# A change to a kernel

A Trainium2 kernel in raw Bass. Each change is traced through the code before it is run; then its result is given, and at the end why.

## The inputs

From the reference program:

~~~python
D_MODEL = 1024
BATCH = 1
SEQ = 512
DEPTH = 2
GRID_W = 64
CTX_LEN = 256
N_EVEN = (DEPTH + 1) // 2
N_ODD = DEPTH // 2
RMS_EPS = 1e-6
POOL_WIDTH = D_MODEL // 2
POOL_WINDOWS = (2, 4, 8, 16)
POOL_GROUP = POOL_WIDTH // len(POOL_WINDOWS)
HG_WIDTH = D_MODEL // 2
HG_HEAD_DIM = 128
HG_HEADS = HG_WIDTH // HG_HEAD_DIM
HG_CHUNK = 64
AB_IN = POOL_WIDTH + 5 * HG_WIDTH
AB_MIX = POOL_WIDTH + HG_WIDTH
ATT_HEAD_DIM = 128
ATT_HEADS = D_MODEL // ATT_HEAD_DIM
ATT_KV_HEADS = 2
ATT_GROUP = ATT_HEADS // ATT_KV_HEADS
ATT_IN = (ATT_HEADS + 2 * ATT_KV_HEADS) * ATT_HEAD_DIM
Q_BLOCK = 128
ROPE_THETA = 10000.0
FFN_HIDDEN = ((8 * D_MODEL + 3 * 256 - 1) // (3 * 256)) * 256
F32 = jnp.float32
N_A_LAYERS = DEPTH // 2
N_B_LAYERS = DEPTH - N_A_LAYERS
GATED_NORM_EPS = 1e-5
SSM_EXPAND = 2
SSM_D_INNER = SSM_EXPAND * D_MODEL
SSM_HEAD_DIM = 64
SSM_N_HEADS = SSM_D_INNER // SSM_HEAD_DIM
SSM_N_GROUPS = 8
SSM_D_STATE = 128
SSM_CONV = 4
SSM_CHUNK = 128
FFN_DIM = 2816
def setup_inputs(seed=0):
    out = dict(first_inputs(seed))
    for name, value in second_inputs(seed + 1).items():
        if name != "x":
            out[name + "_2"] = value
    return out
def setup_inputs(seed=0):
    import zlib
    import numpy as np
    out = dict(_drawn_inputs(seed))
    spreads = {}
    factors = {'norm_g': 2.796,
     'hg_lower': 8.0,
     'hg_onorm_g': 8.0,
     'att_qnorm_g': 8.0,
     'att_knorm_g': 8.0,
     'a_norm_2': 4.427,
     'ssm_conv_b_2': 4.906,
     'ssm_d_2': 200.0,
     'ssm_norm_2': 6.759,
     'kv_norm_2': 8.0,
     'b_norm_2': 8.0,
     'ffn_norm_2': 6.104}
    for name, (base, spread) in spreads.items():
        noise = np.random.default_rng([zlib.crc32(name.encode()), seed]).standard_normal(out[name].shape)
        drawn = base * np.exp(spread * noise) if base else spread * noise
        out[name] = __import__('jax').numpy.asarray(drawn.astype(out[name].dtype))
    for name, factor in factors.items():
        out[name] = (out[name] * factor).astype(out[name].dtype)
    return out
~~~

## The kernel

This version passes the check below. Parts that the changes do not touch are left out, as marked.

~~~python
import numpy as np
import concourse.bass as bass
from concourse import mybir
from contextlib import ExitStack
P = 128
D = 1024
ND = D // P
TL, TC = 512, 256
TA = TL + TC
HID = 2816
NH = HID // P
EPS = 1e-6
GEPS = 1e-5
RAW, SPL = 4, 2
KC = 11
NBANK = 4
# ... lines 17 to 21 left out
NG = 8
NSH = 32
SCALE = float(P) ** -0.5
NEG = -1e30
VEC = {}
# ... lines 27 to 33 left out
CST = {}
# ... lines 35 to 37 left out
    CST[_name] = (_n, _w)
# ... lines 39 to 42 left out
def upto(taken, n, seed=0):
    return taken[0], taken[1] + n + seed
class Counts:
    def __init__(self, make):
        self.make, self.sems, self.at = make, {}, {}
# ... lines 48 to 53 left out
def build(nc, xT, ctxT, cvec, vecs, cst, ada0n, ada0, ada1, w_ab_in, w_ab_out, w_pool, w_f0u, w_f0d, w_att_in, w_att_out,
          w_f1u, w_f1d, w_ssm, w_dt, w_ssm_out, w_kv, w_q, w_o, w_f2u, w_f2d, w_f3u, w_f3d, out):
    f32, f32r = mybir.dt.float32, mybir.dt.float32r
    ALU, ACT, AX = mybir.AluOpType, mybir.ActivationFunctionType, mybir.AxisListType
    ctx = ExitStack()
    with ctx:
# ... lines 60 to 62 left out
        def at(name, shape, off, dt=f32):
# ... lines 64 to 69 left out
        K = 1024
# ... lines 71 to 82 left out
        ident = seq("ident", [P, P])
# ... lines 84 to 87 left out
        small = seq("small", [P, 64])
# ... lines 89 to 92 left out
        two = [ctx.enter_context(nc.psum_tensor(f"two{i}", [P, 1024], f32)) for i in range(4)]
        ps = [two[i // 2][:, 512 * (i % 2):512 * (i % 2) + 512] for i in range(8)]
# ... lines 95 to 100 left out
        def arena(name, shape, off, dt=f32):
            return at(name, shape, A0 + off, dt)
# ... lines 103 to 112 left out
        cnt = Counts(lambda n: ctx.enter_context(nc.semaphore(n)))
# ... lines 114 to 119 left out
        phase_in = cnt.take("phase_in", 0)[0]
# ... lines 121 to 133 left out
        def sig(eng, ins, taken, n=1):
            sent[taken] = sent.get(taken, 0) + n
            ins.then_inc(taken[0], n)
            eng.wait_ge(*upto(taken, sent[taken]))
# ... lines 138 to 140 left out
            def __init__(self):
                phases.append(self)
            def sp(self, sp): pass
            def pool(self, pool): pass
            def act(self, act): pass
            def dve(self, dve): pass
            def pe(self, pe): pass
        def loaded(n_dmas):
            progress["phase_in"] += n_dmas
            return 16 * progress["phase_in"]
# ... lines 151 to 154 left out
            def sp(self, sp, i, j): pass
            def act_first(self, act): pass
            def dve_first(self, dve): pass
            def act(self, act, i, q): pass
            def dve(self, dve, i, q): pass
# ... lines 160 to 397 left out
            def dve(self, dve):
                for t in range(ND):
                    self.tail.dve(self, dve, t)
                    self.side.dve(dve, t, 0)
                self.tail.dve_end(dve)
        class SquareSum:
            def __init__(self, t=TL, acc=None, bufs=None, bank=6, name="sq", between=()):
                self.n, self.bank, self.between = t, bank, between
                self.acc, self.bufs = wk[0] if acc is None else acc, wk[2:4] if bufs is None else bufs
                self.sq_ready, self.sq_added, self.sq_summed = cnt.take(f"{name}_ready", ND), cnt.take(f"{name}_added", ND - 2), cnt.take(f"{name}_summed", 1)
                self.done = upto(self.sq_summed, 1)
# ... lines 409 to 412 left out
            def act(self, act, t, src):
                if t >= 3:
                    act.wait_ge(*upto(self.sq_added, t - 2))
                nc.scalar.activation(self.buf(t), src, ACT.Square, scale=1.0 / 32).then_inc(self.sq_ready[0], 1)
            def dve(self, dve, t):
                j = t - 1
                if 1 <= j:
                    dve.wait_ge(*upto(self.sq_ready, j + 1))
                    sig(nc.vector, nc.vector.tensor_tensor(self.buf(0), self.buf(0), self.buf(j), ALU.add), self.sq_added)
# ... lines 422 to 430 left out
            def __init__(self):
                self.sum = SquareSum()
                self.rstd_ready = cnt.take("rstd_ready", 1)
                self.done = upto(self.rstd_ready, 1)
            def dve(self, g, dve, t):
                self.sum.dve(dve, t)
                dve.wait_ge(*g.tile_done(t))
                nc.vector.tensor_tensor(x[:, t], x[:, t], g.out(t), ALU.add).then_inc(mm_free, 1)
            def act(self, g, act, t):
                if t == 0:
                    nc.scalar.preload_act_table_set(LN_EXP)
                act.wait_ge(*g.tile_read(t))
                self.sum.act(act, t, x[:, t])
# ... lines 444 to 521 left out
            def dve(self, g, dve, t):
                self.sum.dve(dve, t)
# ... lines 524 to 532 left out
            def __init__(self, gain, next_gain):
                super().__init__(gain)
                self.next_gain = next_gain
                self.hi, self.lo = cnt.take("h_hi_ready", ND), cnt.take("h_lo_ready", ND)
# ... lines 537 to 573 left out
            def __init__(self, gain):
                super().__init__(gain)
                self.csum = SquareSum(TC, csq[2], csq, 7, "csq")
                self.c_rstd = cnt.take("c_rstd", 1)
# ... lines 578 to 585 left out
            def dve(self, g, dve, t):
                self.sum.dve(dve, t)
                self.csum.dve(dve, t)
# ... lines 589 to 596 left out
            def __init__(self, dst, t, r=None):
                self.dst, self.t, self.sum = dst, t, SquareSum(t)
                self.r = (rstd if r is None else r)[:, 0:t]
                self.rstd_ready = cnt.take("rstd_ready", 1)
                self.done = upto(self.rstd_ready, 1)
# ... lines 602 to 607 left out
            def dve(self, g, dve, t):
                self.sum.dve(dve, t)
# ... lines 610 to 670 left out
            def act(self, act):
                for k in range(self.nt):
                    act.wait_ge(self.scaled[0], self.scaled[1] + k + 1)
                    bias = self.shift(k) if self.shift else 0.0
                    sig(nc.scalar, nc.scalar.activation(self.hi(k), wk[k % 2][:, 0:self.t], ACT.Identity, bias=bias), self.hi_ready)
        class Residual(Phase):
            def __init__(self, xt, yt, nt, t, gain, rms, gate=None):
                super().__init__()
                self.x, self.y, self.nt, self.t, self.gain, self.rms, self.gate = xt, yt, nt, t, gain, rms, gate
                self.scaled, self.added = cnt.take("y_scaled", nt), cnt.take("x_added", nt)
# ... lines 681 to 699 left out
            def __init__(self, name, off):
                self.raw = [arena(f"{name}_raw{i}", [P, D], off + 4 * K * i) for i in range(2)]
                self.c = arena(f"{name}_c", [P, 2, D], off + 8 * K)
                self.junk = [arena(f"{name}_junk{i}", [P, D], off + (16 + 4 * i) * K) for i in range(2)]
        class AdaC(Phase):
            def __init__(self, bufs, gate):
                super().__init__()
                self.bufs, self.gate = bufs, gate
                self.c_in, self.c_ready = cnt.take("c_in", 32), cnt.take("c_ready", 1)
            def sp(self, sp):
                if self.gate:
                    sp.wait_ge(*self.gate)
                for v in range(2):
                    sp.dma_start(self.bufs.c[:, v], cvec[v:v + 1, :].to_broadcast([P, D])).then_inc(self.c_in[0], 16)
            def act(self, act):
                act.wait_ge(*upto(self.c_in, 32))
                sig(nc.scalar, nc.scalar.activation(self.bufs.c[:, :], self.bufs.c[:, :], ACT.Silu), self.c_ready)
            def dve(self, dve):
                dve.wait_ge(*upto(self.c_ready, 1))
        class AdaRows:
            def __init__(self, w, layer, bufs):
                self.w, self.layer, self.bufs, self.m0, self.col = w, layer, bufs, 32 * layer, 16 - 16 * layer
# ... lines 722 to 731 left out
            def __init__(self, rows, first, per, until):
                self.rows, self.first, self.per, self.until = rows, first, per, until
            def sp(self, sp, i, a, j):
                pair = RAW * i + j - 3
                if 0 <= pair < RAW * self.until:
                    for q in range(2):
                        self.rows.load(sp, self.first + 2 * pair + q, q)
            def dve(self, dve, i, a, part=0, parts=1):
                if a < self.until:
                    for q in range(part * self.per // parts, (part + 1) * self.per // parts):
                        self.rows.chunk(dve, self.first + self.per * i + q, (self.rows.m0 + self.first) // 2 + (self.per // 2) * i + q // 2, q % 2)
# ... lines 743 to 804 left out
            def __init__(self, gain, shift):
                self.gain, self.shift = gain, shift
                self.sq, self.sum, self.c_rstd = cnt.take("c_sq", 1), cnt.take("c_sum", 1), cnt.take("c_rstd", 1)
                self.scaled, self.hi, self.lo = cnt.take("c_norm", ND), cnt.take("c_hi_ready", ND), cnt.take("c_lo_ready", ND)
                self.done = upto(self.lo, ND)
# ... lines 810 to 1006 left out
        class AdaEnd(Phase):
            def __init__(self, layer, a, b, gates, gate):
                super().__init__()
                self.layer, self.a, self.b, self.gates, self.gate = layer, a, b, gates, gate
                self.ready = cnt.take("mods_ready", 1)
                self.done = upto(self.ready, 1)
            def dve(self, dve):
# ... lines 1014 to 1017 left out
                for v in range(2):
                    for q in self.gates:
                        m = (8, 16, 32, 40)[q]
                        ng = V("norm_g", 32 * l + 8 * q, 8)
# ... lines 1022 to 1027 left out
        LAT, CTX = slice(TC, TA), slice(0, TC)
        lbv, omlv = small[:, 8:16], small[:, 16:24]
        f_ready = cnt.take("hg_f", 2 * HEADS)
        def z_evac_act(g, act, i, a):
# ... lines 1032 to 1034 left out
            for n in range(4):
# ... lines 1036 to 1039 left out
                if a >= 2 and n >= 2:
                    back, head = n - 2, a - 2
# ... lines 1042 to 1050 left out
            def __init__(self):
                super().__init__()
                self.val = loaded(2)
                self.diff, self.lb = cnt.take("lb_diff", 1), cnt.take("lb_ready", 1)
# ... lines 1055 to 1059 left out
            def dve(self, dve):
                sig(nc.vector, nc.vector.tensor_tensor(small[:, 24:32], V("hg_lower", 0, 8), V("hg_lower", 8, 8), ALU.subtract), self.diff)
                dve.wait_ge(self.lb[0], self.lb[1] + 1)
                vstep(nc.vector.tensor_scalar(omlv, lbv, -1.0, 1.0, ALU.mult, ALU.add))
            def act(self, act):
                act.wait_ge(self.diff[0], self.diff[1] + 1)
                sig(nc.scalar, nc.scalar.activation(lbv, small[:, 24:32], ACT.Sigmoid), self.lb)
        class Windows:
            def __init__(self, edges):
                self.edges = edges
                self.ready = cnt.take("pool_y", 4)
# ... lines 1071 to 1105 left out
        class Hgrn(Phase):
# ... lines 1107 to 1156 left out
            def sp(self, sp):
                sp.wait_ge(*upto(self.windows.ready, 4))
                sp.dma_start(p_w[:, :, :], w_pool).then_inc(phase_in, 16)
            def pe(self, pe):
                pe.wait_ge(*self.gate)
                def open_slot(*use):
                    at_ = self.uses.index(use)
# ... lines 1164 to 1179 left out
                def turned(dst, src, n):
                    for c in range(n):
                        last = nc.tensor.transpose(dst[:, c], src[:, c * CH:(c + 1) * CH], ident[:])
                    last.then_inc(self.in_ps[0], 1)
# ... lines 1184 to 1258 left out
            def act(self, act):
                def keys(h):
# ... lines 1261 to 1309 left out
            def dve(self, dve):
# ... lines 1311 to 1335 left out
                def mask(h, l):
# ... lines 1337 to 1393 left out
        def y_evac(dst, cdst=None):
# ... lines 1395 to 1404 left out
        class Swiglu:
            def __init__(self, t, hi_buf, lo_buf):
                self.t, self.hi_buf, self.lo_buf = t, hi_buf, lo_buf
                self.silu, self.gated, self.hi = cnt.take("silu_ready", NH), cnt.take("swiglu_gated", NH), cnt.take("hid_hi_ready", NH)
# ... lines 1409 to 1421 left out
            def dve(self, g, dve, i, a):
                for q in range(2):
                    val = g.out(2 * q + 1)
# ... lines 1425 to 1437 left out
        class Rope(Phase):
# ... lines 1439 to 1446 left out
            def sp(self, sp):
                sp.wait_ge(*self.gate)
                for name, dst in (("cos", r_cos), ("sin", r_sin), ("rot", r_rot)):
                    a, w = CST[f"{name}{self.which}"]
                    sp.dma_start(dst[:], cst[:, a:a + w]).then_inc(phase_in, 16)
# ... lines 1452 to 1464 left out
            def pe(self, pe):
                pe.wait_ge(*self.gate)
                pe.wait_ge(phase_in, self.val)
# ... lines 1468 to 1481 left out
            def dve(self, dve):
                dve.wait_ge(*self.gate)
                dve.wait_ge(phase_in, self.val)
# ... lines 1485 to 1499 left out
        class RopeTables(Phase):
            def __init__(self, gate):
                super().__init__()
                self.gate, self.val = gate, loaded(2)
            def sp(self, sp):
                sp.wait_ge(*self.gate)
                for name, dst in (("cos2", r2_cos), ("sin2", r2_sin)):
                    a, w = CST[name]
                    sp.dma_start(dst[:], cst[0:32, a:a + w]).then_inc(phase_in, 16)
        class RopeEvac:
            def __init__(self, dst, tiles, classes, val, total, tail):
                self.classes = classes
                self.dst, self.tiles, self.val = dst, tiles, val
                self.scaled, self.tail = cnt.take("scaled", total), tail
                self.swapped, self.turned, self.roped = cnt.take("rope_swapped", tiles), cnt.take("rope_parts", 2 * tiles), cnt.take("roped", tiles)
            def act(self, g, act, i, a):
                for n in range(4):
# ... lines 1517 to 1524 left out
                    nc.scalar.copy(dst, src).then_inc(mm_free, 1)
            def dve(self, g, dve, i, a):
                if a == 0:
                    dve.wait_ge(phase_in, self.val)
                    dve.wait_ge(*self.tail.done)
                for n in range(4):
# ... lines 1531 to 1534 left out
                    if 4 * a + n < self.tiles:
# ... lines 1536 to 1539 left out
                        nc.vector.tensor_tensor(v, v, r2_cos[:], ALU.mult).then_inc(self.turned[0], 1)
                        nc.vector.tensor_tensor(t, w, r2_sin[:], ALU.mult).then_inc(self.turned[0], 1)
                        dve.wait_ge(self.turned[0], self.turned[1] + 2 * m + 2)
                        nc.vector.tensor_tensor(v, v, t, ALU.add).then_inc(self.roped[0], 1)
        class NextGain(Side):
            def __init__(self, gain):
                self.gain, self.free = gain, cnt.take("h_free", ND - 1)
                self.scaled, self.hi, self.lo = cnt.take("x_scaled", ND), cnt.take("h_hi_ready", ND), cnt.take("h_lo_ready", ND)
# ... lines 1548 to 1550 left out
            def act(self, act, i, n):
                if (i, n) != (2, 3):
                    return
                for k in range(ND):
# ... lines 1555 to 1559 left out
                    nc.scalar.copy(h_hi[:, k], ps[4 + k % 2][:]).then_inc(self.hi[0], 1)
            def dve(self, dve, i, n):
                if (i, n) != (2, 3):
                    return
                for k in range(ND):
                    dve.wait_ge(*upto(self.hi, k + 1))
                    nc.vector.tensor_tensor(h_lo[:, k], ps[4 + k % 2][:], h_hi[:, k].bitcast(f32), ALU.subtract).then_inc(self.lo[0], 1)
        class Tokens(Phase):
            def __init__(self, pairs, gate):
                super().__init__()
                self.groups = [pairs[i:i + 4] for i in range(0, len(pairs), 4)]
                self.gate = gate
                self.turned, self.copied = cnt.take("turned", len(self.groups)), cnt.take("turned_copied", len(self.groups))
                self.done = upto(self.copied, len(self.groups))
            def pe(self, pe):
                pe.wait_ge(*self.gate)
                for i, g in enumerate(self.groups):
                    if i >= 2:
                        pe.wait_ge(*upto(self.copied, i - 1))
                    for j, (src, _) in enumerate(g):
                        last = nc.tensor.transpose(ps[6 + i % 2][:, j * P:(j + 1) * P], src, ident[:])
                    last.then_inc(self.turned[0], 1)
            def act(self, act):
                for i, g in enumerate(self.groups):
                    act.wait_ge(*upto(self.turned, i + 1))
# ... lines 1585 to 1705 stand in the diff
        o2_hi = [arena(f"o2_hi{h}", [P, TL], (56 + 2 * h) * K, f32r) for h in range(8)]
        o2_lo = [arena(f"o2_lo{h}", [P, TL], (72 + 2 * h) * K, f32r) for h in range(8)]
        d_band, d_mask = arena("d_band", [P, 1024], 116 * K), arena("d_mask", [P, 256], 120 * K)
        band_r, mask2_r = arena("band_r", [P, 1024], 116 * K, f32r), arena("mask2_r", [P, 256], 120 * K, f32r)
        d_p = [arena(f"d_p{i}", [P, 1024], 4 * K * i) for i in range(4)]
        d_pt = [arena(f"d_pt{i}", [P, 8, P], (16 + 4 * i) * K) for i in range(2)]
        d_far = [arena(f"d_far{i}", [P, TL], (24 + 2 * i) * K) for i in range(2)]
        d_out = [arena(f"d_out{i}", [P, TL], (28 + 2 * i) * K) for i in range(2)]
        d_w = arena("d_w", [P, TL], 122 * K)
        d_col = arena("d_col", [P, 4, 6, 4], 124 * K)
        ident_r = at("ident_r", [P, P], made["mods0"][0], f32r)
        class Dilated(Phase):
            def __init__(self, gate, early):
                super().__init__()
                self.gate, self.early, self.val = gate, early, loaded(2)
                n, u = 8, 16
                self.masks = cnt.take("lc_hi", 2)
                self.qk, self.row_max, self.neg_max = cnt.take("qk_in_ps", u), cnt.take("row_max", u), cnt.take("neg_max", u)
                self.p_exp, self.p_ln, self.lse = cnt.take("p_exp", u), cnt.take("hg_k_read", u), cnt.take("lc_norm", u)
                self.p_inv, self.p_normed = cnt.take("p_inv", u), cnt.take("p_normed", u)
                self.pt, self.pt_copied, self.pv = cnt.take("pt_in_ps", 2 * u), cnt.take("pt_copied", 2 * u), cnt.take("pv_in_ps", u)
                self.far, self.rows, self.bounded, self.weight = cnt.take("hg_v_read", n), cnt.take("hg_o_ready", n), cnt.take("hg_chained", n), cnt.take("hg_rstd", n)
                self.diff, self.mixed = cnt.take("hg_stepped", 2 * n), cnt.take("hg_gated", n)
                self.hi, self.lo = cnt.take("att_hi", n), cnt.take("att_lo", n)
                self.done = upto(self.lo, n)
            def blocks(self, u):
                return [(n, e) for n in range(4) for e in range(2) if u % 2 or n or e]
            def col(self, u, what):
                return d_col[:, u % 4, ("max", "neg", "sum", "inv", "ln", "lse").index(what)]
            def sp(self, sp):
                sp.wait_ge(*self.early)
                for name, dst in (("band", d_band), ("dilated", d_mask)):
                    a, w = CST[name]
                    sp.dma_start(dst[:], cst[:, a:a + w]).then_inc(phase_in, 16)
            def pe(self, pe):
                def scores(u):
                    h, dst = u // 2, two[u % 2]
                    if u >= 2:
                        pe.wait_ge(*upto(self.p_exp, u - 1))
# ... lines 1745 to 1757 left out
                    last.then_inc(self.qk[0], 1)
                def turned(u):
                    pe.wait_ge(*upto(self.p_normed, u + 1))
                    blocks = self.blocks(u)
                    for g in range(2):
                        if u >= 1:
                            pe.wait_ge(*upto(self.pt_copied, 2 * u + g - 1))
                        for j, (n, e) in enumerate(blocks[4 * g:4 * g + 4]):
                            last = nc.tensor.transpose(ps[4 + g][:, j * P:(j + 1) * P], d_p[u % 4][:, 256 * n + P * e:256 * n + P * e + P], ident[:])
                        last.then_inc(self.pt[0], 1)
                def values(u):
# ... lines 1769 to 1771 left out
                    blocks = self.blocks(u)
                    for j, (n, e) in enumerate(blocks):
                        if j % 4 == 0:
                            pe.wait_ge(*upto(self.pt_copied, 2 * u + j // 4 + 1))
                        v = v2[:, (2 * (e + 1) + h // 4) * 4 + n] if u % 2 else v2[:, h // 4 * 4 + n - 1 + e]
                        last = nc.tensor.matmul(dst[:, n * P:(n + 1) * P], v, d_pt[u % 2][:, j], start=e == 0 or (n, 0) not in blocks, stop=e == 1)
                    last.then_inc(self.pv[0], 1)
# ... lines 1779 to 1788 left out
                pe.wait_ge(*upto(self.masks, 2))
# ... lines 1790 to 1798 left out
            def dve(self, dve):
                def maximum(u):
                        dve.wait_ge(*upto(self.qk, u + 1))
# ... lines 1802 to 1806 left out
                        sig(nc.vector, nc.vector.tensor_scalar(self.col(u, "neg"), self.col(u, "max"), -SCALE, None, ALU.mult), self.neg_max)
                for u in range(16 + 5):
# ... lines 1809 to 1814 left out
                    if 0 <= u - 1 < 16:
                        m = u - 1
                        dve.wait_ge(*upto(self.p_exp, m + 1))
                        sig(nc.vector, nc.vector.reciprocal(self.col(m, "inv"), self.col(m, "sum")), self.p_inv)
                        p = d_p[m % 4][:, :].rearrange("p (n k) -> p n k", n=4)
                        nc.vector.tensor_tensor(p, p, self.col(m, "inv").unsqueeze(2).to_broadcast([P, 4, 256]), ALU.mult).then_inc(self.p_normed[0], 1)
                        dve.wait_ge(*upto(self.p_ln, m + 1))
                        a, b = ("ln", "neg") if m % 2 else ("neg", "ln")
                        nc.vector.tensor_tensor(self.col(m, "lse"), self.col(m, a), self.col(m, b), ALU.subtract).then_inc(self.lse[0], 1)
# ... lines 1824 to 1831 left out
                    if u % 2 == 1 and 0 <= h < 8:
# ... lines 1833 to 1835 left out
                        nc.vector.tensor_tensor(d_out[h % 2][:], d_far[h % 2][:], d_out[h % 2][:], ALU.subtract).then_inc(self.mixed[0], 1)
                        dve.wait_ge(*upto(self.hi, h + 1))
                        nc.vector.tensor_tensor(o2_lo[h][:], d_out[h % 2][:], o2_hi[h][:].bitcast(f32), ALU.subtract).then_inc(self.lo[0], 1)
            def act(self, act):
                nc.scalar.preload_act_table_set(LN_EXP)
                act.wait_ge(phase_in, self.val)
# ... lines 1842 to 1844 left out
                for u in range(16 + 5):
# ... lines 1846 to 1859 left out
                    if u < 16:
# ... lines 1861 to 1864 left out
                        for n in range(4):
                            ins = nc.scalar.activation(d_p[u % 4][:, 256 * n:256 * n + 256], two[u % 2][:, 256 * n:256 * n + 256], ACT.Exp,
                                                       bias=self.col(u, "neg")[:, n:n + 1], scale=SCALE, accum_out=self.col(u, "sum")[:, n:n + 1])
# ... lines 1868 to 1881 left out
        class SsmConv:
            def __init__(self, tail):
                self.tail, self.scaled = tail, cnt.take("scaled", 48)
                self.first, self.tap, self.out = cnt.take("conv_first", 32), cnt.take("conv_tap", 2 * 32), cnt.take("conv_out", 32)
            def act(self, g, act, i, a):
                for n in range(4):
# ... lines 1888 to 1894 left out
                    col = lambda j: vec[:, bass.ds(VEC["conv_w"][0] + 32 * j + t, 1)]
# ... lines 1896 to 1940 left out
        class DtSide(Side):
# ... lines 1942 to 1971 left out
            def act(self, act, i, n):
# ... lines 1973 to 1975 left out
                bias = vec[0:NSH, a:a + 1]
# ... lines 1977 to 2003 left out
            def dve(self, dve, i, n):
# ... lines 2005 to 2007 left out
                bias = vec[0:NSH, a:a + 1]
# ... lines 2009 to 2050 left out
        class Ssd(Phase):
# ... lines 2052 to 2072 left out
            def pe(self, pe):
                tiles = lambda g: ([zx[:, 16 + 2 * g + t] for t in range(2)], zx[:, 32 + g], zx[:, 40 + g])
                def turned_x(g, c2):
                    pe.wait_ge(*upto(self.prev, max(0, 4 * g - 1)))
                    for c in (2 * c2, 2 * c2 + 1):
                        for t in range(2):
                            col = (c % 2) * 256 + t * P
                            last = nc.tensor.transpose(ps[c2][:, col:col + P], tiles(g)[0][t][:, c * CH:(c + 1) * CH], ident[:])
                    last.then_inc(self.xt[0], 1)
                def head(g):
                    _, b, cc = tiles(g)
# ... lines 2084 to 2105 left out
                def total(g):
# ... lines 2107 to 2136 left out
                for g in range(NG):
                    _, b, cc = tiles(g)
# ... lines 2139 to 2297 left out
        class ConvFfn:
            def __init__(self, layer, tail):
                self.layer, self.tail, self.scaled = layer, tail, cnt.take("scaled", 2 * NH)
                self.first, self.tap = cnt.take("conv_first", 2 * NH), cnt.take("conv_tap", 4 * NH)
                self.silu, self.gated, self.hi = cnt.take("silu_ready", NH), cnt.take("swiglu_gated", NH), cnt.take("hid_hi_ready", NH)
            def hid(self, buf, i, q):
                return buf[:, bass.ds(2 * i + q, 1)].rearrange("p o t -> p (o t)")
            def col(self, i, n, j):
                return vec[:, bass.ds(VEC["ffn_conv"][0] + 132 * self.layer + 44 * j + 4 * i + n, 1)]
            def act(self, g, act, i, a):
                for q in range(2):
                    m = 2 * i + q
                    for e in range(2):
                        n = 2 * q + e
                        act.wait_ge(self.scaled[0], self.scaled[1] + 2 * m + e + 1)
                        nc.scalar.activation(wk[n][:], g.out(n), ACT.Identity, scale=self.col(i, n, 2)).then_inc(self.first[0], 1)
# ... lines 2314 to 2317 left out
                    nc.scalar.copy(self.hid(hid_hi, i, q), g.out(2 * q)).then_inc(self.hi[0], 1)
            def dve(self, g, dve, i, a):
                if a == 0:
                    dve.wait_ge(*self.tail.done)
                for q in range(2):
                    m = 2 * i + q
                    for e in range(2):
# ... lines 2325 to 2328 left out
                        for j in (1, 0):
# ... lines 2330 to 2332 left out
                            nc.vector.scalar_tensor_tensor(wk[n][:, back:TL], g.out(n)[:, 0:TL - back], self.col(i, n, j), wk[n][:, back:TL],
                                                           ALU.mult, ALU.add).then_inc(self.tap[0], 1)
# ... lines 2335 to 2339 left out
                    nc.vector.tensor_tensor(self.hid(hid_lo, i, q), gate, self.hid(hid_hi, i, q).bitcast(f32), ALU.subtract).then_inc(mm_free, 2)
        class Load(Phase):
            def __init__(self):
                super().__init__()
            def sp(self, sp):
                sp.dma_start(vec[:], vecs).then_inc(const_in, 16)
                a, w = CST["ident"]
                sp.dma_start(ident[:], cst[:, a:a + w]).then_inc(const_in, 16)
            def dve(self, dve):
# ... lines 2349 to 2351 left out
                for sem_, n in SEEDS:
                    if n and sem_ is not mm_free and sem_ is not chunk_done and sem_ is not split_done:
                        dve.sem_inc(sem_, n)
                dve.wait_ge(const_in, 32)
            def act(self, act):
                act.sem_inc(mm_free, NBANK)
                act.wait_ge(const_in, 32)
                act.wait_ge(dve_step, 1)
# ... lines 2360 to 2366 left out
            def __init__(self, rms):
                super().__init__()
                self.rms, self.scaled = rms, cnt.take("out_scaled", ND)
            def dve(self, dve):
                dve.wait_ge(*self.rms.done)
                for k in range(ND):
                    sig(nc.vector, nc.vector.scalar_tensor_tensor(y[:, k], x[:, k], V("final_norm", k), rstd[:], ALU.mult, ALU.mult), self.scaled)
# ... lines 2374 to 2398 left out
        wins = Windows(hp.val)
        turns0 = AdaTurns(rows0, 0, 8, 4)
        gm = Gemm(w_ab_in, 24, 1, 8, hrhs, ctx_rhs=crhs, evac_act=z_evac_act, peel=(1, 2, 3, 4, 5), gate_k=ap.tile_ready, gate_c=apc.tile_ready, rows=turns0,
                  evac_dve=lambda g, dve, i, a: turns0.dve(dve, i, a) if a < 4 else wins.dve(g, dve, a - 4))
        AdaEnd(0, 16, 48, (1, 2, 3), (ada_used, 4 + 2 * 32))
        hg = Hgrn(gm.all_read, wins)
        tail = BothTail(gain(0, 1))
        gm = OutGemm(w_ab_out, 1, 8, lambda k: (mix_hi[k][:, LAT], mix_lo[k][:, LAT]), tail, ctx_rhs=lambda k: (mix_hi[k][:, CTX], mix_lo[k][:, CTX]),
                     k_gate=lambda k: upto(hg.pool_lo, 4) if k < 4 else upto(hg.mix_lo, k - 3), banks=(0, 1, 2), ctx_banks=(3, 4, 5))
# ... lines 2408 to 2410 left out
        def ffn_add(up, down, ap, evac, tail, early=None):
            g = Gemm(up, 2 * NH, 1, 8, hrhs, evac_act=evac.act, evac_dve=evac.dve, gate_k=ap and ap.tile_ready, table=ACT.Silu, early=early)
            return product(tail, OutGemm(down, 2, KC, lambda k: (hid_hi[:, k], hid_lo[:, k]), tail, banks=(4, 5, 7, 3),
                                         k_gate=lambda k: (mm_free, NBANK + g.tile0 + 2 * k + 2), bank_gate=g.all_read))
# ... lines 2415 to 2420 left out
        gm = OutGemm(w_f0d, 2, KC, lambda k: (hid_hi[:, k], hid_lo[:, k]), tail, gate=rows1.done,
                     k_gate=lambda k: (mm_free, NBANK + gu.tile0 + 2 * k + 2), bank_gate=(mm_free, NBANK + gu.tile0 + 42), side=cn)
# ... lines 2423 to 2428 left out
        gm = OutGemm(w_f0d, 2, KC, lambda k: (hidc_hi[:, k], hidc_lo[:, k]), tail, gate=guc.all_read, t=TC, hi_act=True)
        z1 = arena("z1", [P, 12, TA], 48 * K)
        v1 = arena("v1", [P, 12, P], 84 * K)
        o1_hi = [arena(f"o1_hi{h}", [P, TL], (48 + 3 * h) * K, f32r) for h in range(8)]
        o1_lo = [arena(f"o1_lo{h}", [P, TL], (90 + 2 * h) * K, f32r) for h in range(8)]
        def z1_evac(g, act, i, a):
            for n in range(4):
                act.wait_ge(chunk_done, g.tile(i, n))
                dst = z1[:, bass.ds(4 * i + n, 1)].rearrange("p o t -> p (o t)")
                ins = nc.scalar.copy(dst[:, 0:TL], g.out(n))
                if a == 2:
                    ins = nc.scalar.copy(dst[:, TL:TA], g.ctx_out(n))
                ins.then_inc(mm_free, 1)
                g.side.act(act, i, n)
        cc = CtxChainSide(gain(1, 3), tail, gain(1, 0, 1), shift(1, 0, 1))
        gm = Gemm(w_att_in, 12, 1, 8, lambda k: (h_hi[:, k], h_lat_lo[:, k]), ctx_rhs=crhs, ctx_from=8, evac_act=z1_evac, peel=(1, 2), gate=lat.done,
# ... lines 2445 to 2457 stand in the diff
        sc = SsmConv(r)
        dt = DtSide(at_.done)
        gm = Gemm(w_ssm, 48, 1, 8, hrhs, evac_act=sc.act, evac_dve=sc.dve, peel=(1, 2, 3, 4), gate_k=r.tile_ready, table=ACT.Silu, side=dt, early=r)
        s = Ssd(gm, sc.out, dt)
        r = AddGainTail(vgain("ffn_norm"))
        gm = product(r, OutGemm(w_ssm_out, 2, 8, lambda k: (ssm_hi[k][:], ssm_lo[k][:]), r, gate=s.y_tile(NG - 1, 1), bank_gate=upto(s.rs, NG),
                                k_gate=lambda k: upto(s.lo, k + 1), banks=(4, 5, 7, 3)))
        def conv_ffn(layer, up, down, before, r):
            ffn_add(up, down, None, ConvFfn(layer, before), r, early=before)
            return r
        r = conv_ffn(0, w_f2u, w_f2d, r, AddGainTail(vgain("kv_norm")))
        rt = RopeTables(s.done)
        re = RopeEvac(kv, 6, (2, 3, 4, 5, 8, 9, 10, 11), rt.val, 12, r)
        ng = NextGain(vgain("b_norm"))
        gm = Gemm(w_kv, 12, 1, 8, hrhs, evac_act=re.act, evac_dve=re.dve, peel=(1, 2), early=r, side=ng, free_k=ng.free[0])
        ng.last_read = (chunk_done, gm.tile(2, 3))
        re = RopeEvac(q2, 24, tuple(range(8, 24)), rt.val, 24, r)
        gm = Gemm(w_q, 24, 1, 8, hrhs, evac_act=re.act, evac_dve=re.dve, peel=(1, 2, 3, 4, 5), early=ng)
        tk = Tokens([(kv[:, 6 + v, c * P:(c + 1) * P], v2[:, v * 4 + c]) for v in range(6) for c in range(4)], gm.all_read)
        at_ = Dilated(tk.done, ng.last_read)
        r = AddGainTail(vgain("ffn_norm", 8))
        gm = product(r, OutGemm(w_o, 1, 8, lambda k: (o2_hi[k][:], o2_lo[k][:]), r, k_gate=lambda k: upto(at_.lo, k + 1), banks=(4, 5, 7, 3)))
# ... lines 2480 to 2484 left out
        def _(sp):
# ... lines 2486 to 2488 left out
        def _(pool):
# ... lines 2490 to 2492 left out
        def _(act):
# ... lines 2494 to 2496 left out
        def _(dve):
# ... lines 2498 to 2500 left out
        def _(pe):
            for ph in phases[:STOP]:
                ph.pe(pe)
def tables():
    c = np.zeros((P, NCST), np.float32)
    def put(name, v):
        a, w = CST[name]
        c[:v.shape[0], a:a + w] = v.reshape(v.shape[0], w)
    put("ident", np.eye(P))
    t = np.arange(TL)
    inv = 10000.0 ** (-np.arange(32, dtype=np.float32) / np.float32(32))
    pos = [(t // 64).astype(np.float32), (t % 64).astype(np.float32)]
    ang = [p[None, :] * inv.astype(np.float32)[:, None] for p in pos]
# ... lines 2514 to 2605 left out
~~~

## The check

Each version is built for the chip and then run in the instruction-level simulator with its race detector on. The run must end, and the outputs must be finite and agree with the reference within bounds. A version can fail by a data race, a semaphore race, a deadlock, NaN or inf, wrong values, a read of memory that it has not written, or a refusal by the build. The simulator fills memory that was never written with NaN and refuses most reads of bytes that still belong to an earlier tile. The race detector takes semaphore waits and drains, with what follows from them, as order. Queue order serves between TensorE's matmuls and transposes, except in the row-tile case below; on another engine it does not order a compute instruction's write after an earlier compute instruction's read, whatever the distance. It also counts as data races, when nothing orders them, two engines on one PSUM bank and 32-partition quadrant, reads included; two matmuls from different row tiles of one tiling mode into one bank and quadrant; and two Pool instructions in which different Q7 cores both read or both write the same 16 partitions, the cores being counted from each operand's start partition. A wait on an engine's compute instruction covers its earlier compute instructions. Most reads of SBUF or PSUM bytes last written under another tensor's name are refused, padding included.

## Change 1, to the kernel above

~~~diff
--- before.py
+++ after.py
@@ -1585,121 +1585,92 @@
                     for j, (_, dst) in enumerate(g):
                         ins = nc.scalar.copy(dst, ps[6 + i % 2][:, j * P:(j + 1) * P])
                     sig(nc.scalar, ins, self.copied)
-        s_buf = [arena(f"s_buf{i}", [P, 10 * P], 5 * K * i) for i in range(4)]
-        pt_buf = [arena(f"pt_buf{i}", [P, 10, P], (20 + 5 * i) * K) for i in range(2)]
+        s_buf = [arena(f"s_buf{i}", [P, 6 * P], 3 * K * i) for i in range(4)]
+        pt_buf = [arena(f"pt_buf{i}", [P, 6, TL], (20 + 12 * i) * K) for i in range(2)]
         class Attention(Phase):
-            def __init__(self, units, gate, masks=()):
+            def __init__(self, heads, gate):
                 super().__init__()
-                self.units, self.gate, self.masks = units, gate, masks
-                self.val = loaded(len(masks)) if masks else None
-                n = len(units)
-                self.groups, total = [], 0
-                for u in units:
-                    blocks = len(u["values"])
-                    self.groups.append((total, (blocks + 3) // 4))
-                    total += (blocks + 3) // 4
-                self.qk_in_ps, self.qk_copied, self.row_max = cnt.take("qk_in_ps", n), cnt.take("qk_copied", n), cnt.take("row_max", n)
-                self.neg_max, self.p_exp, self.p_inv = cnt.take("neg_max", n), cnt.take("p_exp", n), cnt.take("p_inv", n)
-                self.p_normed, self.pt_in_ps, self.pt_copied = cnt.take("p_normed", n), cnt.take("pt_in_ps", total), cnt.take("pt_copied", total)
-                self.pv_in_ps, self.att_hi, self.att_lo = cnt.take("pv_in_ps", n), cnt.take("att_hi", n), cnt.take("att_lo", n)
-                self.done = upto(self.att_lo, n)
-            def sp(self, sp):
-                if self.masks:
-                    sp.wait_ge(*self.gate)
-                for name, dst in self.masks:
-                    a, w = CST[name]
-                    sp.dma_start(dst, cst[:, a:a + w]).then_inc(phase_in, 16)
+                self.heads, self.gate, self.n = heads, gate, 4 * len(heads)
+                n, h = self.n, len(heads)
+                self.qk, self.row_max, self.neg_max = cnt.take("qk_in_ps", n), cnt.take("row_max", n), cnt.take("neg_max", n)
+                self.p_exp, self.p_inv, self.p_normed = cnt.take("p_exp", n), cnt.take("p_inv", n), cnt.take("p_normed", n)
+                self.pt, self.pt_copied = cnt.take("pt_in_ps", 2 * n), cnt.take("pt_copied", 2 * n)
+                self.pv, self.hi, self.lo = cnt.take("pv_in_ps", h), cnt.take("att_hi", h), cnt.take("att_lo", h)
+                self.done = upto(self.lo, h)
+            def col(self, u, what):
+                i = 32 + 4 * (u % 4) + ("max", "neg", "sum", "inv").index(what)
+                return small[:, i:i + 1]
             def pe(self, pe):
+                def scores(u):
+                    head = self.heads[u // 4]
+                    if u >= 2:
+                        pe.wait_ge(*upto(self.p_exp, u - 1))
+                    for keys, a, w in head["keys"]:
+                        last = nc.tensor.matmul(two[u % 2][:, a:a + w], head["q"][u % 4], keys, start=True, stop=True)
+                    last.then_inc(self.qk[0], 1)
+                def turned(u):
+                    pe.wait_ge(*upto(self.p_normed, u + 1))
+                    for g in range(2):
+                        if u >= 1:
+                            pe.wait_ge(*upto(self.pt_copied, 2 * u + g - 1))
+                        for c in range(4 * g, 4 if g == 0 else 6):
+                            last = nc.tensor.transpose(ps[4 + g][:, c % 4 * P:(c % 4 + 1) * P], s_buf[u % 4][:, c * P:(c + 1) * P], ident[:])
+                        last.then_inc(self.pt[0], 1)
+                def values(h, quarter):
+                    if quarter == 0:
+                        if h >= 2:
+                            pe.wait_ge(*upto(self.lo, h - 1))
+                        pe.wait_ge(*upto(self.pt_copied, 8 * h + 8))
+                    for c in ((0, 1), (2,), (3, 4), (5,))[quarter]:
+                        last = nc.tensor.matmul(ps[6 + h % 2][:], self.heads[h]["values"][c], pt_buf[h % 2][:, c], start=c == 0, stop=c == 5)
+                    if quarter == 3:
+                        last.then_inc(self.pv[0], 1)
                 pe.wait_ge(*self.gate)
-                n = len(self.units)
-                for u in range(n + 3):
-                    if u < n:
-                        if u >= 1:
-                            pe.wait_ge(*upto(self.qk_copied, u))
-                        for b, (keys, w, _) in enumerate(self.units[u]["segs"]):
-                            last = nc.tensor.matmul(ps[b][:, 0:w], self.units[u]["q"][b], keys, start=True, stop=True)
-                        last.then_inc(self.qk_in_ps[0], 1)
-                    if 0 <= u - 2 < n:
+                for u in range(self.n + 6):
+                    if 0 <= u - 2 < self.n:
+                        turned(u - 2)
+                    if u < self.n:
+                        scores(u)
+                    if u >= 6:
+                        values((u - 6) // 4, (u - 6) % 4)
+            def dve(self, dve):
+                for u in range(self.n + 7):
+                    if 0 <= u - 1 < self.n:
+                        m = u - 1
+                        dve.wait_ge(*upto(self.p_exp, m + 1))
+                        sig(nc.vector, nc.vector.reciprocal(self.col(m, "inv"), self.col(m, "sum")), self.p_inv)
+                        p = s_buf[m % 4][:]
+                        nc.vector.tensor_scalar(p, p, self.col(m, "inv"), None, ALU.mult).then_inc(self.p_normed[0], 1)
+                    if u < self.n:
+                        dve.wait_ge(*upto(self.qk, u + 1))
+                        sig(nc.vector, nc.vector.tensor_reduce(self.col(u, "max"), two[u % 2][:, 0:6 * P], AX.X, ALU.max), self.row_max)
+                        sig(nc.vector, nc.vector.tensor_scalar(self.col(u, "neg"), self.col(u, "max"), -SCALE, None, ALU.mult), self.neg_max)
+                    if u >= 10 and (u - 10) % 4 == 0:
+                        h = (u - 10) // 4
+                        dve.wait_ge(*upto(self.hi, h + 1))
+                        nc.vector.tensor_tensor(self.heads[h]["lo"], ps[6 + h % 2][:], self.heads[h]["hi"].bitcast(f32), ALU.subtract).then_inc(self.lo[0], 1)
+            def act(self, act):
+                for u in range(self.n + 6):
+                    if 0 <= u - 2 < self.n:
                         m = u - 2
-                        g0, ng = self.groups[m]
-                        nv = len(self.units[m]["values"])
-                        pe.wait_ge(*upto(self.p_normed, m + 1))
-                        for g in range(ng):
-                            if g0 + g >= 3:
-                                pe.wait_ge(*upto(self.pt_copied, g0 + g - 2))
-                            for j in range(4 * g, min(4 * g + 4, nv)):
-                                last = nc.tensor.transpose(ps[3 + (g0 + g) % 3][:, (j % 4) * P:(j % 4 + 1) * P],
-                                                           s_buf[m % 4][:, j * P:(j + 1) * P], ident[:])
-                            last.then_inc(self.pt_in_ps[0], 1)
-                    if 0 <= u - 3 < n:
-                        m = u - 3
-                        g0, ng = self.groups[m]
-                        vals = self.units[m]["values"]
-                        if m >= 2:
-                            pe.wait_ge(*upto(self.att_lo, m - 1))
-                        pe.wait_ge(*upto(self.pt_copied, g0 + ng))
-                        for j, v in enumerate(vals):
-                            last = nc.tensor.matmul(ps[6 + m % 2][:, 0:P], v, pt_buf[m % 2][:, j], start=j == 0, stop=j == len(vals) - 1)
-                        last.then_inc(self.pv_in_ps[0], 1)
-            def dve(self, dve):
-                if self.masks:
-                    dve.wait_ge(phase_in, self.val)
-                n = len(self.units)
-                width = lambda u: P * len(self.units[u]["values"])
-                for u in range(n + 4):
-                    if u < n:
-                        mx, nm = (small[:, 32 + 4 * (u % 4) + i:33 + 4 * (u % 4) + i] for i in range(2))
-                        dve.wait_ge(*upto(self.qk_in_ps, u + 1))
+                        h, n = m // 4, m % 4
+                        if h >= 2 and n == 0:
+                            act.wait_ge(*upto(self.pv, h - 1))
+                        for g in range(2):
+                            c0, c1 = 4 * g, 4 if g == 0 else 6
+                            act.wait_ge(*upto(self.pt, 2 * m + g + 1))
+                            nc.scalar.copy(pt_buf[h % 2][:, c0:c1, n * P:(n + 1) * P],
+                                           ps[4 + g][:, 0:(c1 - c0) * P].rearrange("p (j t) -> p j t", j=c1 - c0)).then_inc(self.pt_copied[0], 1)
+                    if u < self.n:
+                        act.wait_ge(*upto(self.neg_max, u + 1))
                         if u >= 4:
-                            g0, ng = self.groups[u - 4]
-                            dve.wait_ge(*upto(self.pt_in_ps, g0 + ng))
-                        off = 0
-                        for b, (_, w, mask) in enumerate(self.units[u]["segs"]):
-                            dst = s_buf[u % 4][:, off:off + w]
-                            if mask is None:
-                                last = nc.vector.tensor_copy(dst, ps[b][:, 0:w])
-                            else:
-                                last = nc.vector.tensor_tensor(dst, ps[b][:, 0:w], mask, ALU.add)
-                            off += w
-                        sig(nc.vector, last, self.qk_copied)
-                        sig(nc.vector, nc.vector.tensor_reduce(mx, s_buf[u % 4][:, 0:off], AX.X, ALU.max), self.row_max)
-                        sig(nc.vector, nc.vector.tensor_scalar(nm, mx, -SCALE, None, ALU.mult), self.neg_max)
-                    if 0 <= u - 1 < n:
-                        m = u - 1
-                        sm, rc = (small[:, 34 + 4 * (m % 4) + i:35 + 4 * (m % 4) + i] for i in range(2))
-                        dve.wait_ge(*upto(self.p_exp, m + 1))
-                        sig(nc.vector, nc.vector.reciprocal(rc, sm), self.p_inv)
-                        p = s_buf[m % 4][:, 0:width(m)]
-                        sig(nc.vector, nc.vector.tensor_scalar(p, p, rc, None, ALU.mult), self.p_normed)
-                    if 0 <= u - 4 < n:
-                        m = u - 4
-                        dve.wait_ge(*upto(self.att_hi, m + 1))
-                        sig(nc.vector, nc.vector.tensor_tensor(self.units[m]["lo"], ps[6 + m % 2][:, 0:P], self.units[m]["hi"].bitcast(f32),
-                                                               ALU.subtract), self.att_lo)
-            def act(self, act):
-                n = len(self.units)
-                for u in range(n + 3):
-                    if u < n:
-                        nm, sm = (small[:, 33 + 4 * (u % 4) + i:34 + 4 * (u % 4) + i] for i in range(2))
-                        w = P * len(self.units[u]["values"])
-                        act.wait_ge(*upto(self.neg_max, u + 1))
-                        sig(nc.scalar, nc.scalar.activation(s_buf[u % 4][:, 0:w], s_buf[u % 4][:, 0:w], ACT.Exp, bias=nm, scale=SCALE,
-                                                            accum_out=sm), self.p_exp)
-                    if 0 <= u - 2 < n:
-                        m = u - 2
-                        g0, ng = self.groups[m]
-                        nv = len(self.units[m]["values"])
-                        if m >= 2:
-                            act.wait_ge(*upto(self.pv_in_ps, m - 1))
-                        for g in range(ng):
-                            e = min(4, nv - 4 * g)
-                            act.wait_ge(*upto(self.pt_in_ps, g0 + g + 1))
-                            sig(nc.scalar, nc.scalar.copy(pt_buf[m % 2][:, 4 * g:4 * g + e],
-                                                          ps[3 + (g0 + g) % 3][:, 0:e * P].rearrange("p (j t) -> p j t", j=e)), self.pt_copied)
-                    if 0 <= u - 3 < n:
-                        m = u - 3
-                        act.wait_ge(*upto(self.pv_in_ps, m + 1))
-                        sig(nc.scalar, nc.scalar.copy(self.units[m]["hi"], ps[6 + m % 2][:, 0:P]), self.att_hi)
+                            act.wait_ge(*upto(self.pt, 2 * (u - 4) + 2))
+                        nc.scalar.activation(s_buf[u % 4][:], two[u % 2][:, 0:6 * P], ACT.Exp, bias=self.col(u, "neg"), scale=SCALE,
+                                             accum_out=self.col(u, "sum")).then_inc(self.p_exp[0], 1)
+                    if u >= 9 and (u - 9) % 4 == 0:
+                        h = (u - 9) // 4
+                        act.wait_ge(*upto(self.pv, h + 1))
+                        nc.scalar.copy(self.heads[h]["hi"], ps[6 + h % 2][:]).then_inc(self.hi[0], 1)
         kv = arena("kv", [P, 12, TL], 32 * K)
         q2 = arena("q2", [P, 24, TL], 56 * K)
         v2 = arena("v2", [P, 24, P], 104 * K)
@@ -2445,13 +2416,12 @@
                   side=cc, gate_ctx=cc.done)
         rp = Rope([(z1[:, j, 0:TL], TL, V("qn")) for j in range(8)] + [(z1[:, 8 + j], TA, V("kn")) for j in range(2)], 1, gm.all_read, r_t)
         tk = Tokens([(z1[:, 10 + v, c * P:(c + 1) * P], v1[:, v * 6 + c]) for v in range(2) for c in range(6)], rp.done)
-        at_ = Attention([dict(q=[z1[:, h, n * P:(n + 1) * P]] * 2,
-                              segs=[(z1[:, 8 + h // 4, 0:TL], TL, None), (z1[:, 8 + h // 4, TL:TA], TC, None)],
+        at_ = Attention([dict(q=[z1[:, h, n * P:(n + 1) * P] for n in range(4)],
+                              keys=[(z1[:, 8 + h // 4, 0:TL], 0, TL), (z1[:, 8 + h // 4, TL:TA], TL, TC)],
                               values=[v1[:, (h // 4) * 6 + c] for c in range(6)],
-                              hi=o1_hi[h][:, n * P:(n + 1) * P], lo=o1_lo[h][:, n * P:(n + 1) * P])
-                         for h in range(8) for n in range(4)], tk.done)
+                              hi=o1_hi[h][:], lo=o1_lo[h][:]) for h in range(8)], tk.done)
         r = NormAddTail(gain(0, 1, 1))
-        gm = OutGemm(w_att_out, 1, 8, lambda k: (o1_hi[k][:], o1_lo[k][:]), r, gate=at_.done)
+        gm = OutGemm(w_att_out, 1, 8, lambda k: (o1_hi[k][:], o1_lo[k][:]), r, k_gate=lambda k: upto(at_.lo, k + 1))
         ap = Apply(xt, ND, TL, gain(0, 2, 1), shift(0, 1, 1), hhi, hlo, r)
         r = NormAddGainTail(gain(0, 3, 1), vgain("a_norm"))
         gm = ffn_add(w_f1u, w_f1d, ap, Swiglu(TL, hid_hi, hid_lo), r)
~~~

### Trace

1. The diff by hunk.
 - Buffers: `s_buf` becomes four tiles `[P, 6 * P]` at 3K steps. `pt_buf` becomes two tiles `[P, 6, TL]` at 20K and 32K.
 - `Attention.__init__` takes heads: 32 units (h, n), with counts 32 (`qk`, `row_max`, `neg_max`, `p_exp`, `p_inv`, `p_normed`), 64 (`pt`, `pt_copied`) and 8 (`pv`, `hi`, `lo`). `qk_copied` and the mask path go.
 - `pe`: scores into `two[u % 2]`, transposes into `ps[4 + g]`, values into `ps[6 + h % 2]`.
 - `dve`: max read from PSUM, deferred `lo`.
 - `act`: exp from PSUM to `s_buf`, copies to `pt_buf`, `hi`.
 - Call site: per-head dicts, and `OutGemm` changes `gate=at_.done` to `k_gate`.

2. Space. `s_buf` is 6*128*4 = 3072 bytes, so the four tiles fill 0 to 12K. `pt_buf` is 6*512*4 = 12 KiB, so 20–32K and 32–44K. `z1` starts at 48K, `v1` covers 84–90K and `o1_lo` 90–106K; no overlap. The bytes 30–44K are newly used. The first ACT write there follows `act.wait_ge(*upto(self.pt, ...))`, a PE transpose behind `pe.wait_ge(*self.gate)`, which is the end of Tokens, itself behind `rp.done`. ACT has also waited on `neg_max`, covering earlier DVE work. The holders of those bytes before `z1` are in left-out lines; no printed concurrent user appears.

3. Does `o1_hi[h]`, at 48+3h K, destroy a query still needed? It lies on the first 2K of `z1[:, h]`, the queries of head h. ACT writes it at u = 4h+9 after `pv` reaches h+1. PE increments `pv` in `values(h, 3)` at u = 4h+9, after `scores(4h+9)`, and head h's scores ended at u = 4h+3. The wait on a PE instruction covers those reads. Keys at `z1[:, 8]` start at 72K, above `o1_hi[7]`, which ends at 71K.

4. Score banks. At u=0, PE writes `two[0]` columns 0–511 and 512–767, hence banks 0 and 1, each its own group; at u=1, banks 2 and 3. At u=2 it waits `p_exp` 1, meaning exp(0). Exp(0) waited `neg_max` 1, and DVE's `sig` on `row_max` precedes that, so both readers are finished. DVE max and ACT exp on one bank are ordered by `neg_max`. At u=31, `p_exp` 30 covers exp(29). Matmul widths 512 and 256 each fit one bank, and the Trainium skill allows one instruction to read several PSUM banks.

5. Transposes. For m=0, g=0 takes c 0..3 and g=1 takes `range(4, 6)`. For m=1, g=0 it waits `pt_copied` 1, the copy (0,0); g=1 waits 2. For m=31, waits are 61 and 62, the copies of m=30. Exact. The copy of m=31 sets 63 and 64, so the 64 taken matches.

6. Does `s_buf` get overwritten too soon? Exp(4) waits `pt` 2, the transposes of m=0, which waited `p_normed` 1, which follows the DVE multiply. ACT's own earlier write is covered by the same chain. Exp(31) waits `pt` 56, m=27. Closed by `act.wait_ge(*upto(self.pt, 2 * (u - 4) + 2))`.

7. Values. At u=6, `values(0,0)` waits `pt_copied` 8, i.e. copies of m=0..3; the last of those come at ACT iteration 5. Quarters use c = (0,1), (2), (3,4), (5): start at 0, stop at 5. The last, u=37, gives h=7, quarter 3. Intervening transposes and scores go to other banks, so `start` clears nothing in bank 6 or 7; the zero region is one bank. Shapes: `v` is keys by 128, `pt_buf[h % 2][:, c]` keys by 512, output [128, 512] fp32, exactly one bank. Bank reuse at h=2 waits `lo` 1, head 0; `lo` follows `hi`, so ACT's read is covered too.

8. `pt_buf` reuse: at h=2, n=0 (u=10), ACT waits `pv` 1, set by PE at u=9. All six matmuls of head 0 are finished. The other three units write other columns.

9. Could the engines wait in a ring? PE u needs p_normed(u-2), DVE iteration u-1's first part; that needs exp(u-2), ACT iteration u-2; that needs neg_max(u-2) from DVE iteration u-2, and scores(u-2). ACT iteration u-2 first copies m=u-4, transposed at PE u-2 before scores(u-2). The `pt_copied` waits for m=u-3 are met at ACT iteration u-1, fed by PE u-1. At u=10 ACT's `pv` 1 is from PE u=9; PE values(2,0) at u=14 wants `lo` 1, DVE u=10, which wants `hi` 1, ACT u=9. Every dependency points to an earlier place. ACT runs to u=37 (h=7) and DVE to u=38 (h=7), so the tails fit.

10. Columns in `small`. Inv(m) is written by `reciprocal` after inv(m-4) was read by an unwaited `tensor_scalar`; is that DVE write after read ordered? The intervening `sig` on `row_max` waits on a later DVE instruction and covers it. Neg(u) overwrites what exp(u-4) read; DVE has waited `p_exp` u by then. Sum(u) by ACT follows `neg_max` u+1, after reciprocal(u-4). Max and neg are each waited by `sig`. No missing edge.

11. Counts and single incrementers. Each semaphore is raised by one engine in its order, with as many increments as taken: `pv`, `hi`, `lo` 8 each. The removed `qk_copied` has no remaining printed waiter. `masks` was empty here, so `phase_in` counts do not move.

12. `OutGemm` without `gate`. PE comes to it after `values(7, 3)`, then waits `lo` k+1 per k; that covers `o1_lo` and, through DVE's `hi` wait, `o1_hi`. Its default banks are in a left-out line. Banks 0–5: PE has already waited `pt_copied` 64, which ACT posts after exp(31), and DVE's reads precede that. Banks 6 and 7 would be exposed only to a first tile begun before `lo` 8; the SquareSum defaults put 6 to another purpose. Any output tile is finished only after `k_gate(7)`, so evacuation into other buffers follows all of attention. The left-out body may use `gate` elsewhere, but `w_o` is called without one too, so None is accepted.

13. Arithmetic. Exp uses scale SCALE and bias -SCALE*max over 768 columns; the sum is over the same 768; normalisation precedes transposition. Key block c matches `v1[(h // 4) * 6 + c]`. The written operands are fp32 in SBUF, or f32r for `hi` and `lo` as previously. `DtSide(at_.done)` still finds `done`.

14. Weighing. No printed access is left unordered and no ring was found. The riskiest new access is exp reading `two[u % 2]` directly while PE runs ahead; `pe.wait_ge(*upto(self.p_exp, u - 1))` closes it. What remains open is the unseen default banks of `OutGemm` and former users of 30–44K. A pass is forecast; a data race would be the next candidate.

Verdict before the run: it passes the check (chance of passing: 87 in 100).

### Result

The version deadlocked.

~~~text
DeadlockException: Deadlock detected!
simulate(): machine quiescent with 49 timeline(s) still parked — deadlock:
  core 0 I-16962: parked on SemWait { wait: SyncWait { sync_type: semaphore, id: 215, ant_name: Some("att_lo"), wait_mode: sem_ge_imm, wait_value: Some(9), wait_reg: None }, receive_overhead_ns: 29 }
  core 0 I-16984: 
~~~

## Trying a fix

The printed part of the message, cut at I-16984, shows I-16962 parked on `att_lo` for 9. Attention takes eight counts of that semaphore, from a likely base of 0, so its own `k_gate` would wait for 1 to 8. The change replaced `gate=at_.done`, read at the call, by `k_gate=lambda k: upto(at_.lo, k + 1)`, which looks up `at_` only when the phases are emitted. By then `at_ = Dilated(tk.done, ng.last_read)` has rebound it, and its `lo` starts eight counts higher: k = 0 gives 8 + 1 = 9. The `w_att_out` product therefore waits for a head of a phase that runs after it. The repair can fix Attention's `lo` at the call. The gates on `hg`, `s` and the last `at_` are not rebound in print.

~~~diff
--- before.py
+++ after.py
@@ -2422,5 +2422,5 @@
                               hi=o1_hi[h][:], lo=o1_lo[h][:]) for h in range(8)], tk.done)
         r = NormAddTail(gain(0, 1, 1))
-        gm = OutGemm(w_att_out, 1, 8, lambda k: (o1_hi[k][:], o1_lo[k][:]), r, k_gate=lambda k: upto(at_.lo, k + 1))
+        gm = OutGemm(w_att_out, 1, 8, lambda k: (o1_hi[k][:], o1_lo[k][:]), r, k_gate=lambda k, lo=at_.lo: upto(lo, k + 1))
         ap = Apply(xt, ND, TL, gain(0, 2, 1), shift(0, 1, 1), hhi, hlo, r)
         r = NormAddGainTail(gain(0, 3, 1), vgain("a_norm"))
~~~

The default argument is evaluated while `at_` is still the Attention phase, so the eight waits become 1 to 8, all reached by its DVE. The per-head gate stays, and no count or buffer moves. The patch assumes that `k_gate` is called with one argument, as the other printed lambdas require. The open risk is a race that the deadlock hid, in the default banks of `OutGemm` or in the former users of 30–44K. A pass is likelier. Chance of passing: 87 in 100.

The patched version passed the check.

The pass confirms the late lookup as the fault. The default `lo=at_.lo` cures it: the per-head gate asked for by the change stays, and no other wait is added or given up. Naming the `Attention` object apart and using that name in the lambda would serve too. The base of 0 and the one-argument call rested on left-out lines. The patched version was not run on a chip.

## Why change 1 failed

The deciding rule is Python's late binding of closure names, applied to this code: a lambda's body looks a name up when it is called, an argument or a default when that line runs. Before the change, `gate=at_.done` was evaluated at the call and so was protected.

A chip would hang too (not run): the emitted wait can never be met, and an unsatisfiable semaphore wait is a cause that the Trainium skill's "Debugging Trainium Hangs" lists.

The trace in hindsight. Step 12 went wrong: "then waits `lo` k+1 per k". It read `at_` inside the lambda as the object the name holds on that line, and never asked when the lambda runs. Step 9's ring search covered only the loops inside `Attention`, so step 14's "no ring was found" did not include this wait.

The printed code shows it: `at_` is assigned again further down, and the phase methods are called only at the end of `build`, in `for ph in phases[:STOP]`. Step 11 counted `lo` as 8 without noting that a later phase takes the same semaphore by name, which lets a wait beyond this phase's counts exist.

Step 13's `DtSide(at_.done)` does hold, since that argument is evaluated at the call. The open points of step 14, the default banks and 30–44K, are not what failed: the patched version leaves both as they were and passed.

To carry over. When an eagerly evaluated gate is replaced by a lambda that the builder calls later, look for every later assignment to each name the lambda captures. Where there is one, fix the object on the line that makes the lambda, by a default argument or by a name of its own, and not by what the name holds when the phases are emitted.
